# A change to a kernel

A Trainium2 kernel in Tile. Each change is traced through the code before it is run; then its result is given, and at the end why.

## The inputs

From the reference program:

~~~python
D_MODEL = 1024
BATCH = 1
SEQ = 256
DEPTH = 2
A_HEADS = 4
A_DK = 128
A_DV = 128
CONV_K = 4
B_HEADS = 4
B_DK = 128
B_DV = 128
CHUNK = 64
C_HEADS = 16
C_KV_HEADS = 4
C_GROUP = C_HEADS // C_KV_HEADS
C_HD = 64
WINDOW = 128
ROPE_THETA = 10000.0
D_FF = 4 * D_MODEL
PLE_DIM = 256
EPS = 1e-6
N_EVEN = (DEPTH + 1) // 2
N_ODD = DEPTH // 2
A_QK = A_HEADS * A_DK
A_V = A_HEADS * A_DV
B_QK = B_HEADS * B_DK
B_V = B_HEADS * B_DV
A_CONV_CH = 2 * A_QK + A_V
A_COLS = 2 * A_QK + A_V + 2 * A_HEADS + A_V
B_COLS = 2 * B_QK + B_V + 2 * B_HEADS + B_V
IN_COLS = A_COLS + B_COLS
MIX_AB = A_V + B_V
C_Q = C_HEADS * C_HD
C_KV = C_KV_HEADS * C_HD
C_COLS = C_Q + 2 * C_KV
F32 = jnp.float32
MEM_LEN = 256
N_HEADS_GROUP = 4
HEAD_DIM = 64
GROUP_WIDTH = N_HEADS_GROUP * HEAD_DIM
N_GROUPS = 5
MIX_WIDTH = N_GROUPS * GROUP_WIDTH
MLA_Q_RANK = 192
MLA_KV_RANK = 128
MLA_NOPE_DIM = 64
MLA_ROPE_DIM = 32
MLA_QK_DIM = MLA_NOPE_DIM + MLA_ROPE_DIM
DIFF_QK_DIM = HEAD_DIM // 2
MOBA_TOPK = 3
def setup_inputs(seed=0):
    out = dict(first_inputs(seed))
    for name, value in second_inputs(seed + 1).items():
        if name != "x":
            out[name + "_2"] = value
    return out
def setup_inputs(seed=0):
    import zlib
    import numpy as np
    out = dict(_drawn_inputs(seed))
    spreads = {}
    factors = {'i_bias_b': 64.0,
     'attn_norm_2': 3.189,
     'mem_norm_2': 8.0,
     'mla_cq_norm_2': 8.0,
     'mla_ckv_norm_2': 8.0,
     'mla_q_norm_2': 8.0,
     'mla_k_norm_2': 8.0,
     'fox_q_norm_2': 8.0,
     'fox_k_norm_2': 8.0,
     'moba_q_norm_2': 8.0,
     'moba_k_norm_2': 8.0,
     'diff_lambda_2': 5.048,
     'diff_q_norm_2': 8.0,
     'diff_k_norm_2': 8.0,
     'diff_sub_norm_2': 6.961,
     'mem_q_norm_2': 8.0,
     'mem_k_norm_2': 8.0,
     'ffn_conv_b_2': 8.0}
    for name, (base, spread) in spreads.items():
        noise = np.random.default_rng([zlib.crc32(name.encode()), seed]).standard_normal(out[name].shape)
        drawn = base * np.exp(spread * noise) if base else spread * noise
        out[name] = jnp.asarray(drawn.astype(out[name].dtype))
    for name, factor in factors.items():
        out[name] = (out[name] * factor).astype(out[name].dtype)
    return out
~~~

## The kernel

This version passes the check below. Parts that the changes do not touch are left out, as marked.

~~~python
import math
from contextlib import ExitStack
import numpy as np
import concourse.bass as bass
import concourse.tile as tile
from concourse import mybir
from concourse._compat import with_exitstack
F32 = mybir.dt.float32
F32R = mybir.dt.float32r
BF16 = mybir.dt.bfloat16
I32 = mybir.dt.int32
AF = mybir.ActivationFunctionType
OP = mybir.AluOpType
AX = mybir.AxisListType.X
P = 128
D = 1024
EPS = 1e-6
NEG = -1e30
NRAW = 2
NHL = 4
NW2 = 32
NGB = 3
NSM = 64
PARTS = 4
SLACK = 2
AHEAD = 3000
COLS = {}
ROWS = {}
def _put(table, name, width):
    at = sum(w for _, w in table.values())
    table[name] = (at, width)
# ... lines 32 to 41 left out
NCOLS = sum(w for _, w in COLS.values())
_put(ROWS, "freq", 60)
_put(ROWS, "sinks", 16)
for _l in range(2):
    _put(ROWS, f"lam{_l}", 128)
    _put(ROWS, f"sub{_l}", 64)
    _put(ROWS, f"gcq{_l}", 192)
# ... lines 49 to 54 left out
NROWS = sum(w for _, w in ROWS.values())
CF = {}
for _n, _w in (("ident", 128), ("ones", 128), ("triu", 128), ("oneh", 65)):
    _put(CF, _n, _w)
NCF = sum(w for _, w in CF.values())
CB = {}
for _n, _w in (("ident", 128), ("m0", 512), ("m1", 512), ("mc", 512), ("mt", 512), ("mb", 384), ("inv", 7 * 128)):
    _put(CB, _n, _w)
NCB = sum(w for _, w in CB.values())
def _constants():
# ... lines 65 to 69 left out
    def setf(name, v):
        at, w = CF[name]
        f[:, at : at + w] = v
# ... lines 73 to 78 left out
        same = (row // (2 * b)) == (col // (2 * b))
# ... lines 80 to 87 left out
    def setb(name, v):
        at, w = CB[name]
        b[:, at : at + w] = v
    setb("ident", np.eye(P))
    setb("m0", np.tile(tri, (1, 4)))
# ... lines 93 to 97 left out
    setb("mt", np.tile(trit, (1, 4)))
# ... lines 99 to 101 left out
def _tpack(w):
    c = w.shape[1]
    return w.reshape(8, P, c // 256, 256).transpose(2, 1, 0, 3).reshape(c // 256, P, 2048)
def _npack(w, n, kpb):
    k, c = w.shape
    kb = k // P // kpb
    return w.reshape(kb, kpb, P, c // n, n).transpose(3, 0, 2, 1, 4).reshape((c // n) * kb, P, kpb * n)
def layout(x):
    f32 = np.float32
    A = {}
# ... lines 112 to 140 left out
        A[f"wm{l}"] = np.concatenate([uq, x["mla_w_ukv_2"][l]], 1)[None]
        A[f"wk{l}"] = _npack(x["mem_w_kv_2"][l], 512, 4)
        A[f"wo{l}"] = _npack(x["w_o_2"][l], 1024, 2)
        A[f"fg{l}"] = _tpack(x["ffn_w_gate_2"][l])
        A[f"fu{l}"] = _tpack(x["ffn_w_up_2"][l])
        A[f"fd{l}"] = _npack(x["ffn_w_down_2"][l], 1024, 2)
    ng = x["norm_gains"]
    rows = [ng[l, i] for l in range(2) for i in range(4)]
    rows += [x[n][l] for n in ("attn_norm_2", "ffn_norm_2", "mem_norm_2") for l in range(2)]
    rows += [np.concatenate([np.tile(x["norm_a"][0], 4), x["norm_b"][0].reshape(-1)]),
             x["b_qkv_c"][0][:1024], np.concatenate([x["b_qkv_c"][0][1024:], np.zeros(512, f32)]), x["b_o_c"][0]]
    A["gb"] = np.broadcast_to(np.stack(rows, 0)[:, None, :], (len(rows), P, D))
    cols = np.zeros((P, NCOLS), f32)
    def setc(name, v):
        at, wd = COLS[name]
        cols[: v.shape[0], at : at + wd] = v.reshape(v.shape[0], wd)
    setc("conv", x["conv_a"][0].reshape(4, 12, P).transpose(2, 1, 0).reshape(P, 48))
    gb = np.zeros((P, 1), f32)
    gs = np.ones((P, 1), f32)
    for q, b in ((0, x["dt_bias"][0]), (1, x["f_bias_b"][0]), (3, x["i_bias_b"][0])):
        gb[32 * q : 32 * q + 4, 0] = b
    gs[32:64] = -1.0
    al = np.zeros((P, 1), f32)
    al[0:4, 0] = x["a_log"][0]
    setc("gbias", gb)
    setc("gsgn", gs)
    setc("alog", al)
    one = np.ones(64, f32)
    def setk(name, g, n):
        if COLS[name][1] == 1:
            return setc(name, np.tile(g, n))
        z = np.zeros((n, g.size, n), f32)
        for i in range(n):
            z[i, :, i] = g
        setc(name, z.reshape(P, n))
    setk("half", one, 2)
    for l in range(2):
        setc(f"mla_q{l}", np.concatenate([one[:32], x["mla_q_norm_2"][l][32:]]))
        setc(f"mla_k{l}", np.concatenate([one[:32], x["mla_k_norm_2"][l][32:]]))
        for s in ("q", "k"):
            setc(f"fox_{s}{l}", np.concatenate([x[f"fox_{s}_norm_2"][l], one[:1]]))
            m = np.concatenate([one[:16], x[f"moba_{s}_norm_2"][l][16:]])
            setk(f"moba_{s}{l}", m, 2)
            d = np.concatenate([one[:8], x[f"diff_{s}_norm_2"][l][8:]])
            setk(f"diff_{s}{l}", d, 4)
            setk(f"mem_{s}{l}", x[f"mem_{s}_norm_2"][l], 2)
        cw = np.concatenate([x["ffn_conv_w_2"][l], x["ffn_conv_b_2"][l][None]], 0)
        setc(f"fconv{l}", cw.reshape(4, 22, P).transpose(2, 1, 0).reshape(P, 88))
    A["cols"] = cols
    r = np.zeros((NROWS,), f32)
    def setr(name, v):
        at, wd = ROWS[name]
        r[at : at + wd] = v
    fr = [f32(10000.0) ** (-np.arange(32, dtype=f32) / f32(32))]
    for rot in (32, 16, 8):
        fr.append(f32(500000.0) ** (-np.arange(0, rot, 2, dtype=f32) / f32(rot)))
    setr("freq", np.concatenate(fr))
    setr("sinks", x["sinks_c"][0])
    for l in range(2):
        setr(f"lam{l}", x["diff_lambda_2"][l].reshape(-1))
        setr(f"sub{l}", x["diff_sub_norm_2"][l])
        setr(f"gcq{l}", x["mla_cq_norm_2"][l])
        setr(f"gckv{l}", x["mla_ckv_norm_2"][l])
        setr(f"foxb{l}", x["fox_b_f_2"][l])
        for n, wd in (("mla", 32), ("moba", 16), ("diff", 8)):
            for s in ("q", "k"):
                g = x[f"{n}_{s}_norm_2"][l][:wd]
                setr(f"rg_{n}_{s}{l}", g)
                setr(f"rs_{n}_{s}{l}", np.concatenate([g[wd // 2 :], g[: wd // 2]]))
    A["rows"] = np.broadcast_to(r[None], (P, NROWS))
    A["cf"], A["cb"] = _constants()
    return {k: np.ascontiguousarray(v) for k, v in A.items()}
class Op:
    __slots__ = ("eng", "call", "args", "kwargs", "cost", "lag", "preds", "succs", "tiles", "table", "rank", "done")
def _size(ap):
    n = 1
    for s in ap.shape[1:]:
        n *= s
    return n
class Recorder:
    TABLES = {AF.Ln: 1, AF.Sin: 2, AF.Silu: 3}
    LAG = {"pe": {"pe": 0, "act": 197, "dve": 196, "pool": 197, "sp": 1300},
           "act": {"pe": 271, "act": 160, "dve": 142, "pool": 155, "sp": 1300},
           "dve": {"pe": 270, "act": 128, "dve": 127, "pool": 155, "sp": 1300},
           "pool": {"pe": 200, "act": 90, "dve": 69, "pool": 97, "sp": 1300},
           "sp": dict.fromkeys(("pe", "act", "dve", "pool", "sp"), 1600)}
    def __init__(self, nc):
        self.engines = {"pe": nc.tensor, "act": nc.scalar, "dve": nc.vector, "pool": nc.gpsimd, "sp": nc.sync}
        self.ops, self.pools, self.tile_pool, self.seen = [], {}, {}, {}
    def engine(self, name):
        rec = self
        class Engine:
            def __getattr__(self, call):
                return lambda *a, **k: rec.note(name, call, a, k)
        return Engine()
    def new(self, pool, bufs, tile):
        self.pools[pool] = bufs
        self.tile_pool[tile.name] = pool
        return tile
    def box(self, x):
        ap = x if isinstance(x, bass.AP) else x[:, :]
        if ap.space == bass.MemoryType.DRAM:
            return None
        if ap.space == bass.MemoryType.PSUM:
            return ap.name, 0, P, 0, 1
        steps = ap.ap
        row = 1
        for s in ap.tensor.shape[1:]:
            row *= s
        p0, f0 = divmod(ap.offset, row)
        return ap.name, p0, p0 + steps[0][1], f0, f0 + sum((n - 1) * s for s, n in steps[1:]) + 1
    def note(self, eng, call, args, kwargs):
        op = Op()
        op.eng, op.call, op.args, op.kwargs = eng, call, args, kwargs
        op.preds, op.succs, op.tiles = {}, [], []
        op.table = self.TABLES.get(args[2], 0) if call == "activation" and args[2] != AF.Copy else None
        isap = lambda x: hasattr(x, "tensor") or hasattr(x, "tag_meta")
        outs = [kwargs[k] for k in ("out", "accum_out") if k in kwargs and isap(kwargs[k])]
        ins = [v for k, v in kwargs.items() if k not in ("out", "accum_out") and isap(v)]
        rest = [a for a in args if isap(a)]
        if "out" not in kwargs:
            outs.append(rest.pop(0))
        op.cost, op.lag = self.price(op, outs[-1], rest + ins), self.LAG[eng]
        i = len(self.ops)
        for x, write in [(x, False) for x in rest + ins] + [(x, True) for x in outs]:
            b = self.box(x)
            if b is not None:
                self.touch(i, op, b, write)
        self.ops.append(op)
    def touch(self, i, op, b, write):
        name = b[0]
        if name not in self.seen:
            self.seen[name] = ([], [])
        if name not in op.tiles and name in self.tile_pool:
            op.tiles.append(name)
        reads, writes = self.seen[name]
        def meet(o):
            return o[1] < b[2] and b[1] < o[2] and o[3] < b[4] and b[3] < o[4]
        for j, o in writes + reads if write else writes:
            if j != i and meet(o):
                op.preds[j] = True
        if write:
            def kept(o):
                return not (b[1] <= o[1] and o[2] <= b[2] and b[3] <= o[3] and o[4] <= b[4])
            reads[:] = [(j, o) for j, o in reads if kept(o) or j == i]
            writes[:] = [(j, o) for j, o in writes if kept(o)]
            writes.append((i, b))
        else:
            reads.append((i, b))
    def price(self, op, out, ins):
        n = _size(ins[0] if op.call == "tensor_reduce" else out)
        per_row = sum(x.shape[-1] == 1 and len(x.shape) == 2 for x in ins[1:]) if n > 1 else 0
        psum = any(x.space == bass.MemoryType.PSUM for x in ins)
        if op.eng == "pe":
            if op.call == "transpose":
                return 107
            return 0.417 * _size(ins[1]) * (1 if ins[1].dtype in (F32R, BF16) else 4)
        if op.eng == "act":
            return n / 1.2 + (51 if psum else 93) + 93 * (per_row + ("accum_out" in op.kwargs))
        if op.eng == "dve":
            single = op.call in ("tensor_scalar", "tensor_copy") and not psum
            rate = 6.25 if op.call == "reciprocal" else 0.52 if single else 1.04
            return 69 + rate * n + 61 * per_row * (op.call != "tensor_tensor")
        if op.eng == "pool":
            return 38 + 0.82 * n if op.call == "memset" else 170 + 2.5 * n + 66 * per_row
        return 50 + P * 4 * n / 360.0
    def order(self):
        ops = self.ops
        n = len(ops)
        for i, op in enumerate(ops):
            for j in op.preds:
                ops[j].succs.append(i)
        for op in reversed(ops):
            op.rank = op.cost + max((ops[j].rank + op.lag[ops[j].eng] for j in op.succs), default=0.0)
        first, last = {}, {}
        for i, op in enumerate(ops):
            for t in op.tiles:
                first.setdefault(t, i)
                last[t] = i
        left = {}
        for op in ops:
            for t in op.tiles:
                left[t] = left.get(t, 0) + 1
        use = {p: np.zeros(n + 1, np.int32) for p in self.pools}
        pool = self.tile_pool
        for t in first:
            use[pool[t]][first[t] : last[t] + 1] += 1
        for p, u in use.items():
            assert u.max() <= self.pools[p], (p, int(u.max()), self.pools[p])
        slots = {p: [0.0] * b for p, b in self.pools.items()}
        wait = [len(op.preds) for op in ops]
        ready_at = [0.0] * n
        free = {e: 0.0 for e in self.engines}
        table, taken = 0, set()
        avail = {e: [] for e in self.engines}
        for i, op in enumerate(ops):
            if not wait[i]:
                avail[op.eng].append(i)
        p0, gone, out = 0, [False] * n, []
        while len(out) < n:
            best = None
            for e, cand in avail.items():
                pick = None
                limit = p0 + AHEAD
                for i in cand:
                    if i > limit:
                        continue
                    op = ops[i]
                    at = max(free[e], ready_at[i])
                    if pick is not None and at > pick[0] and at > pick[3]:
                        continue
                    ok = True
                    for t in op.tiles:
                        if t not in taken:
                            p = pool[t]
                            if first[t] > p0 and use[p][p0 : first[t]].max() >= self.pools[p]:
                                ok = False
                                break
                            at = max(at, min(slots[p]))
                    if not ok:
                        continue
                    key = (max(at, free[e]), -op.rank)
                    if pick is None or key < pick[1]:
                        pick = (at, key, i, free[e])
                if pick is not None and (best is None or pick[0] < best[0]):
                    best = (pick[0], pick[2])
            at, i = best
            op = ops[i]
            cost = op.cost
            if op.table is not None and op.table != table:
                cost += 1300
                table = op.table
            end = at + cost
            free[op.eng] = end
            avail[op.eng].remove(i)
            gone[i] = True
            out.append((at, i))
            for t in op.tiles:
                p = pool[t]
                if t not in taken:
                    taken.add(t)
                    slots[p].remove(min(slots[p]))
                    use[p][p0 : first[t]] += 1
                left[t] -= 1
                if not left[t]:
                    slots[p].append(end + 150)
                    use[p][p0 : last[t] + 1] -= 1
            for j in op.succs:
                ready_at[j] = max(ready_at[j], end + op.lag[ops[j].eng])
                wait[j] -= 1
                if not wait[j]:
                    avail[ops[j].eng].append(j)
            while p0 < n and gone[p0]:
                p0 += 1
        self.total, self.starts = max(free.values()), {i: at for at, i in out}
        return [i for _, i in out]
    def issue(self):
        for i in self.order():
            op = self.ops[i]
            getattr(self.engines[op.eng], op.call)(*op.args, **op.kwargs)
class Loom:
    def __init__(self):
        self.chains, self.finished, self.busy = [], set(), False
    def spawn(self, chain, key=None):
        self.chains.append((chain, key))
        self.step()
    def step(self):
        if self.busy:
            return
        self.busy = moved = True
        while moved:
            moved = False
            for c in list(self.chains):
                if c not in self.chains:
                    continue
                while True:
                    x = next(c[0], self)
                    if x is Loom:
                        break
                    moved = True
                    if x is self:
                        self.chains.remove(c)
                        self.finished.add(c[1])
                        break
        self.busy = False
    def join(self, *keys):
        self.step()
        assert all(k in self.finished for k in keys), keys
    def drain(self):
        self.step()
        assert not self.chains, [c[1] for c in self.chains]
    def until(self, ready, *keys):
        while not all(k in ready for k in keys):
            yield Loom
@with_exitstack
def program(ctx, tc, A, out, dbg=None):
    nc = tc.nc
    rec = Recorder(nc)
    act, dve, pe, sp, pool = (rec.engine(n) for n in ("act", "dve", "pe", "sp", "pool"))
    uid = [0]
    loom = Loom()
    cpool = ctx.enter_context(tc.tile_pool(name="cpool", bufs=1))
    rawp = ctx.enter_context(tc.tile_pool(name="rawp", bufs=NRAW))
    hlp = ctx.enter_context(tc.tile_pool(name="hlp", bufs=NHL))
    w2p = ctx.enter_context(tc.tile_pool(name="w2p", bufs=NW2))
    gbp = ctx.enter_context(tc.tile_pool(name="gbp", bufs=NGB))
    smp = ctx.enter_context(tc.tile_pool(name="smp", bufs=NSM))
    psp = ctx.enter_context(tc.tile_pool(name="psp", bufs=8, space=bass.MemoryType.PSUM))
    def nm(s):
        uid[0] += 1
        return f"{s}{uid[0]}"
    def w2(a=None, dt=F32):
        t = rec.new("w2", NW2 - SLACK, w2p.tile([P, 512], dt, tag="w2", name=nm("w")))
        return t.rearrange("p (a b) -> p a b", a=a) if a else t[:, :]
    def small(w=32):
        t = rec.new("sm", NSM - SLACK, smp.tile([P, 32], F32, tag="sm", name=nm("s")))
        return t[:, :w]
    def acc():
        return rec.new("ps", 8, psp.tile([P, 512], F32, tag="ps", name=nm("ps")))[:, :]
    def wk(a=None):
        t = acc()
        return t.rearrange("p (a b) -> p a b", a=a) if a else t
    def f(ap):
        return ap.bitcast(F32)
    def fold(ap, a):
        return ap.rearrange("p (a b) -> p a b", a=a)
    def flat(ap):
        return ap.rearrange("p a b -> p (a b)")
    def bc(ap, n):
        s = list(ap.shape)
        return ap.unsqueeze(len(s)).to_broadcast(s + [n])
    def bm(ap, n):
        s = list(ap.shape)
        return ap.unsqueeze(1).to_broadcast([s[0], n] + s[1:])
    def ts(t):
        return slice(t * P, (t + 1) * P)
    def halves(ap):
        return [ap[:, 0:512], ap[:, 512:1024]]
    def dump(name, ap):
        if dbg is not None and name in dbg:
            sp.dma_start(out=dbg[name], in_=ap)
    def dumph(n):
        for t in range(2):
            dump(f"{n}_{t}", h[t])
    cf = cpool.tile([P, NCF], F32, name="cf")
    cb = cpool.tile([P, NCB], BF16, name="cb")
    cols = cpool.tile([P, NCOLS], F32, name="cols")
    rows = cpool.tile([P, NROWS], F32, name="rows")
    pos = cpool.tile([P, 4], I32, name="pos")
    h = [cpool.tile([P, D], F32, name=f"h{t}") for t in range(2)]
    aTh = cpool.tile([P, 8, 256], F32R, name="aTh")
    aTl = cpool.tile([P, 8, 256], F32R, name="aTl")
    def gain(i):
        t = rec.new("gb", NGB, gbp.tile([P, D], F32, tag="gb", name=nm("gb")))
        sp.dma_start(out=t, in_=A["gb"][i])
        return t
    def cfv(n):
        at, w = CF[n]
        return cf[:, at : at + w]
    def cbv(n):
        at, w = CB[n]
        return cb[:, at : at + w]
    def col(n, i=0):
        at, w = COLS[n]
        return cols[:, at + i : at + i + 1]
    def rowv(n):
        at, w = ROWS[n]
        return rows[:, at : at + w]
    ident = cfv("ident")
    identb = cbv("ident")
    def pick(row):
        return ident[:, row : row + 1].to_broadcast([P, P])
    def block(name, i, k, w):
        n = k * w
        raw = rec.new("raw", NRAW, rawp.tile([P, 2048], F32, tag="raw", name=nm("raw")))
        sp.dma_start(out=raw[:, :n], in_=A[name][i])
        hi = rec.new("hi", NHL, hlp.tile([P, 2048], F32R, tag="hi", name=nm("hi")))
        lo = rec.new("lo", NHL, hlp.tile([P, 2048], F32R, tag="lo", name=nm("lo")))
        for j in range(PARTS):
            c = slice(j * n // PARTS, (j + 1) * n // PARTS)
            act.activation(hi[:, c], raw[:, c], AF.Copy)
            dve.tensor_tensor(lo[:, c], raw[:, c], f(hi[:, c]), op=OP.subtract)
        return fold(hi[:, :n], k), fold(lo[:, :n], k)
    def split_into(hi, lo, src):
        act.activation(hi, src, AF.Copy)
        dve.tensor_tensor(lo, src, f(hi), op=OP.subtract)
    def tmm(bank, hi, lo, n=2):
        for j in range(n):
            c = ts(j)
            o = bank[:, j, :]
            for k in range(8):
                pe.matmul(o, hi[:, k, c], aTh[:, k, :], start=(k == 0), stop=False)
                pe.matmul(o, hi[:, k, c], aTl[:, k, :], start=False, stop=False)
                pe.matmul(o, lo[:, k, c], aTh[:, k, :], start=False, stop=(k == 7))
                if k % 4 == 3:
                    loom.step()
    def nmm(banks, a, hi, lo, first, last, n=512):
        for i, b in enumerate(banks):
            pe.matmul(b[:, :n], a[0], hi[:, i * n : (i + 1) * n], start=first, stop=False)
        for i, b in enumerate(banks):
            pe.matmul(b[:, :n], a[0], lo[:, i * n : (i + 1) * n], start=False, stop=False)
        for i, b in enumerate(banks):
            pe.matmul(b[:, :n], a[1], hi[:, i * n : (i + 1) * n], start=False, stop=last)
    def lagged(n, lag):
        return [x for i in range(n + lag) for x in ((i, 0), (i - lag, 1)) if 0 <= x[0] < n]
    def tail_lagged(n, tail):
        s = [(i, t) for i in range(n - tail) for t in range(2)]
        return s + [(i, t) for t in range(2) for i in range(n - tail, n)]
    def stream(name, items, acts, kpb, halves_, n, seq, done, before=None):
# ... lines 550 to 555 left out
        banks, live = {}, {}
# ... lines 557 to 573 left out
    def a_T(t, k):
        return aTh[:, k, ts(t)], aTl[:, k, ts(t)]
    def rsqrt_of(x, w, eng, buf=None):
        new = (lambda: small(w)[: x.shape[0]]) if buf is None else (lambda: buf()[: x.shape[0], :w])
        z, t, q = new(), new(), new()
        dve.tensor_scalar(z.bitcast(I32), x.bitcast(I32), -0.5, 1597463007.0, op0=OP.mult, op1=OP.add)
        c = 3.0 / 8.0
        def xzz():
            if w == 1:
                eng.tensor_scalar(t, z, z, x, op0=OP.mult, op1=OP.mult)
            else:
                eng.tensor_tensor(t, z, z, op=OP.mult)
                eng.tensor_tensor(t, t, x, op=OP.mult)
        def addmul(o, a, s, b):
            if w == 1:
                eng.tensor_scalar(o, a, s, b, op0=OP.add, op1=OP.mult)
            elif eng is dve:
                eng.scalar_tensor_tensor(o, a, s, b, op0=OP.add, op1=OP.mult)
            else:
                p = new()
                eng.tensor_scalar(p, a, s, None, op0=OP.add)
                eng.tensor_tensor(o, p, b, op=OP.mult)
# ... lines 596 to 602 left out
    def rsq(ms, w=1, eng=None):
        x = small(w)
        dve.tensor_scalar(x, ms, EPS, None, op0=OP.add)
        return rsqrt_of(x, w, eng or pool)
    def meansq(srcs, d):
        s = small(len(srcs))
        for i, a in enumerate(srcs):
            act.activation(w2()[:, : a.shape[-1]], a, AF.Square, scale=d ** -0.5, accum_out=s[:, i : i + 1])
        if len(srcs) == 1:
            return s
        o = small(1)
        dve.tensor_tensor(o, s[:, 0:1], s[:, 1:2], op=OP.add)
        return o
    def transposes(srcs):
        b = wk(4)
        for i, s in enumerate(srcs):
            pe.transpose(b[: s.shape[-1], i, :], s, ident)
        return b
    def to_aT(t, q, src):
        b = transposes([src[:, ts(i)] for i in range(4)])
        split_into(aTh[:, 4 * q : 4 * q + 4, ts(t)], aTl[:, 4 * q : 4 * q + 4, ts(t)], b)
    def pair_T(src):
        b = transposes([src[:, ts(i)] for i in range(2)])
        d = w2(4, F32R)
        split_into(d[:, 0:2, :], d[:, 2:4, :], b[:, 0:2, :])
        return lambda j: (d[:, j, :], d[:, 2 + j, :])
    def four_T(src):
        b = transposes([src[:, ts(i)] for i in range(4)])
        hi, lo = w2(4, F32R), w2(4, F32R)
        split_into(hi, lo, b)
        return lambda j: (hi[:, j, :], lo[:, j, :])
    def scaled_T(t, g, r):
        xs = [w2(), w2()]
        for q in range(2):
            dve.tensor_tensor(xs[q], halves(h[t])[q], halves(g)[q], op=OP.mult)
        yield
        for q in range(2):
            to_aT(t, q, xs[q])
        r[t] = rsq(meansq(halves(h[t]), D))
    def normed_T(t, g):
        r = rsq(meansq(halves(h[t]), D))
        xs = [w2(), w2()]
        for q in range(2):
            dve.scalar_tensor_tensor(xs[q], halves(h[t])[q], r, halves(g)[q], op0=OP.mult, op1=OP.mult)
        yield
        for q in range(2):
            to_aT(t, q, xs[q])
# ... lines 650 to 663 left out
    def rope(dst, x, tc_, ts_, nh, half):
        n = 2 * half
        a = fold(w2()[:, : nh * n], nh)
        b = fold(w2()[:, : nh * n], nh)
        dve.tensor_tensor(a, x, bm(tc_, nh), op=OP.mult)
        dve.tensor_tensor(b[:, :, :half], x[:, :, half:], bm(ts_[:, :half], nh), op=OP.mult)
        dve.tensor_tensor(b[:, :, half:], x[:, :, :half], bm(ts_[:, half:], nh), op=OP.mult)
        dve.tensor_tensor(dst, a, b, op=OP.add)
    def scores(t, qT, kT, heads, nk, mask):
        b = wk(len(heads))
        n = len(heads)
        for i, hd in enumerate(heads):
            pe.matmul(b[:, i, :nk], qT(hd)[:, ts(t)], kT(hd)[:, :nk], start=(mask is None or i == 0), stop=(mask is None))
        if mask is not None:
            pe.matmul(flat(b)[:, : n * nk], identb, mask, start=False, stop=True)
        return b
# ... lines 680 to 698 left out
    def flat_T(e, n):
        b = transposes([e[:, ts(i)] for i in range(n)])
        pT = w2(4)
        act.activation(pT[:, :n, :], b[:, :n, :], AF.Copy)
        return pT
# ... lines 704 to 734 left out
    def mixer_ab(end):
# ... lines 736 to 834 left out
        def delta(hp):
            q, k = st["c", hp], st["c", 2 + hp]
            R = st["R"]
# ... lines 838 to 866 left out
            Y = w2(4)
# ... lines 868 to 870 left out
            X = w2(4)
            act.activation(X, b, AF.Copy)
            for lv in range(1, 7):
# ... lines 874 to 885 left out
                if lv < 6:
# ... lines 887 to 891 left out
                    X = xn
                yn = w2(4)
                dve.tensor_tensor(yn, Y, yb, op=OP.subtract)
                Y = yn
# ... lines 896 to 909 left out
            S = w2(4)
# ... lines 911 to 953 left out
        def mlstm(hp):
            yield from loom.until(st, *[(n, t) for n in ("r", "en", "o") for t in range(2)], ("vb", 0, hp), ("vb", 1, hp))
            qb, kb = st["b", hp], st["b", 2 + hp]
            R = st["R"]
# ... lines 958 to 1020 left out
        def b_copy(bi, ps):
            yy = w2(2)
            act.activation(yy, ps, AF.Copy)
            st["b", bi] = yy
# ... lines 1025 to 1053 left out
        def before(it, t):
            j = it[1]
            loom.join(*([("B", j - 2)] if j >= 2 else [("A", j, t)]))
# ... lines 1057 to 1074 left out
            yield
            yield
            b = transposes([flat(y)[:, ts(i)] for i in range(4)])
            for i in range(2):
                if c < 2:
                    act.activation(qT[2 * c + i][:, :, ts(t)], b[:, 2 * i : 2 * i + 2, :], AF.Copy)
                else:
                    for u in range(2):
                        act.activation(kT[u][i][:, :, ts(t)], b[:, 2 * i : 2 * i + 2, :], AF.Copy, scale=col("half", u))
            if c == 2:
                vn[t] = fold(x[:, 256:512], 4)
                return
            for g in (2 * c, 2 * c + 1):
                loom.spawn(attention(t, lambda hd: qT[hd // 4][:, (hd // 2) % 2, :],
                                     lambda hd: kT[hd % 2][hd // 8][:, (hd // 4) % 2, :],
                                     lambda s, hd: vn[s][:, hd // 4, :],
                                     lambda a, g=g: done.__setitem__((g, t), a), 0.125,
                                     [4 * g + i for i in range(4)], rowv("sinks")[:, 4 * g : 4 * g + 4], "mc"), ("C", g, t))
        def nat_done(c, t, banks):
            loom.spawn(prep(c, t, banks[0]), ("prep", c, t))
        items = [(c, 2 * c + i, 4 * i) for c in (2, 0, 1) for i in range(2)]
        stream("w1n", items, a_T, 4, 1, 512, lagged(6, 2), nat_done)
        items = [(0, j, 2 * j) for j in range(4)]
        stream("w1o", items, lambda t, k: done[k // 2, t](k % 2), 2, 2, 512, tail_lagged(4, 2), end,
               lambda it, t: loom.join(("C", it[1], t)))
    def pre_ff1(l, t, banks, g1, g2, r, bias=None):
        if bias is not None:
            m = []
            for q in range(2):
                y = w2()
                dve.tensor_tensor(y, banks[q], halves(bias)[q], op=OP.add)
                m.append(y)
            banks = m
        residual(t, banks, g1)
        yield from scaled_T(t, g2, r)
    def per_layer_input(l):
        pr = w2()
        sp.dma_start(out=pr, in_=A["pT"][l])
        ph, pl = w2(2, F32R), w2(2, F32R)
        split_into(ph, pl, fold(pr, 2))
        pw = [None, None]
        def done(c, t, banks):
            pw[t] = [w2(), w2()]
            for q in range(2):
                act.activation(pw[t][q], banks[q], AF.Copy, scale=0.5)
        stream(f"wp{l}", [(0, 0, 0)], lambda t, k: (ph[:, k, ts(t)], pl[:, k, ts(t)]), 2, 2, 512, [(0, 0), (0, 1)], done)
        return pw
    def ff1(l, r, pw, end):
        down = [[acc(), acc()], [acc(), acc()]]
        n = 16
        def up(u):
            hi, lo = block(f"wu{l}", u, 8, 256)
            ps = wk(2)
            tmm(ps, hi, lo)
            a, sq = w2(2), w2(2)
            hh, hl = w2(2, F32R), w2(2, F32R)
            act.activation(a, ps, AF.Relu)
            dve.tensor_tensor(sq, a, a, op=OP.mult)
            split_into(hh, hl, sq)
            return hh, hl
        def dn(u, hid, w, t):
            for j in range(2):
                nmm(down[t], (hid[0][:, j, ts(t)], hid[1][:, j, ts(t)]), w[0][:, j, :], w[1][:, j, :],
                    u == 0 and j == 0, u == n - 1 and j == 1)
                loom.step()
        prev = up(0)
        for u in range(1, n):
            cur = up(u)
            w = block(f"wd{l}", u - 1, 2, 1024)
            if u < n - 1:
                dn(u - 1, prev, w, 0)
                dn(u - 1, prev, w, 1)
            else:
                w_, prev_ = w, prev
            prev = cur
        w = block(f"wd{l}", n - 1, 2, 1024)
        g3 = gain(4 * l + 3)
        def post(t):
            r2 = small(1)
            dve.tensor_tensor(r2, r[t], r[t], op=OP.mult)
            residual(t, down[t], g3, pre=r2)
            yield
            yield
            for q in range(2):
                to_aT(t, q, halves(h[t])[q])
        for t in range(2):
            dn(n - 2, prev_, w_, t)
            dn(n - 1, prev, w, t)
            loom.spawn(post(t), ("post", l, t))
        def gate_done(c, t, banks):
            loom.spawn(gate(t, banks), ("gate", l, t))
        def gate(t, banks):
            for q in range(2):
                s = w2()
                act.activation(s, banks[q], AF.Tanh, scale=0.5)
                dve.scalar_tensor_tensor(s, s, 1.0, pw[t][q], op0=OP.add, op1=OP.mult)
                hq = halves(h[t])[q]
                dve.tensor_tensor(hq, hq, s, op=OP.add)
            yield from end(t)
        stream(f"wg{l}", [(0, j, 2 * j) for j in range(4)], a_T, 2, 2, 512, lagged(4, 2), gate_done,
               lambda it, t: loom.join(("post", l, t)))
    def headnorm(x, dst, nh, d):
        sq = fold(w2()[:, : nh * d], nh)
        act.activation(sq, x, AF.Square, scale=d ** -0.5)
        ms = small(nh)
        dve.tensor_reduce(ms, sq, axis=AX, op=OP.add)
        r = rsq(ms, nh)
        dve.tensor_tensor(dst, x, bc(r, d), op=OP.mult)
    def pairs_T(t, x, dst, g):
        b = transposes([flat(x[:, 2 * i : 2 * i + 2, :]) for i in range(2)])
        for i, d in enumerate(dst if isinstance(dst, list) else [dst]):
            act.activation(d[:, :, ts(t)], b[:, 0:2, :], AF.Copy, scale=col(g, i))
    def heads_T(t, x, dst, k, g):
        b = transposes([x(i) for i in range(4)])
        for i in range(2):
            act.activation(dst[i][:k, :, ts(t)], b[:k, 2 * i : 2 * i + 2, :], AF.Copy, scale=col(g)[:k])
    def pair_view(T):
        return lambda hd: (T[hd % 2] if isinstance(T, list) else T)[:, hd // 2, :]
    def memory_T(l):
        g = gain(12 + l)
        parts, r = {}, {}
        def chain(t):
            xm, xs = [w2(), w2()], [w2(), w2()]
            for q in range(2):
                sp.dma_start(out=xm[q], in_=A["memx"][t][:, q * 512 : (q + 1) * 512])
                dve.tensor_tensor(xs[q], xm[q], halves(g)[q], op=OP.mult)
            r[t] = rsq(meansq(xm, D))
            yield
            for q in range(2):
                parts[t, q] = four_T(xs[q])
                yield
        for t in range(2):
            loom.spawn(chain(t), ("memT", l, t))
        return parts, r
    def memory(l, parts, r):
        kT, v = [w2(2), w2(2)], {}
        def prep(t, bank):
            x = w2()
            act.activation(x, bank, AF.Copy, scale=r[t])
            kn = w2(8)[:, 0:4, :]
            headnorm(fold(x[:, 0:256], 4), kn, 4, 64)
            v[t] = fold(x[:, 256:512], 4)
            yield
            yield
            pairs_T(t, kn, kT, f"mem_k{l}")
        def done(c, t, banks):
            loom.spawn(prep(t, banks[0]), ("mem", l, t))
        loom.join(("memT", l, 0), ("memT", l, 1))
        stream(f"wk{l}", [(0, 0, 0), (0, 1, 4)], lambda t, k: parts[t, k // 4](k % 4), 4, 1, 512, tail_lagged(2, 2), done)
        return kT, v
    def rope_tables2(l):
        tab = {}
        for n, w, at in (("mla", 32, 32), ("moba", 16, 48), ("diff", 8, 56)):
            for s in ("q", "k"):
                for t in range(2):
                    a = cpool.tile([P, 2 * w], F32, tag=f"tab{n}{s}{t}", name=nm("tab"))
                    hw = w // 2
                    c_, s_ = cos_[t][:, at : at + hw], sin_[t][:, at : at + hw]
                    av = a.rearrange("p (u a b) -> p u a b", u=2, a=2)
                    dve.tensor_tensor(av[:, 0], bm(c_, 2), fold(rowv(f"rg_{n}_{s}{l}"), 2), op=OP.mult)
                    dve.tensor_tensor(av[:, 1], bm(s_, 2), fold(rowv(f"rs_{n}_{s}{l}"), 2), op=OP.mult)
                    dve.tensor_scalar(a[:, w : w + hw], a[:, w : w + hw], -1.0, None, op0=OP.mult)
                    tab[n, s, t] = (a[:, 0:w], a[:, w : 2 * w])
        lv = rowv(f"lam{l}")
        lp, l2, lam = small(), small(2), small(1)
        lq = small()
        dve.tensor_tensor(lp, lv[:, 0:32], lv[:, 32:64], op=OP.mult)
        dve.tensor_tensor(lq, lv[:, 64:96], lv[:, 96:128], op=OP.mult)
        dve.tensor_reduce(l2[:, 0:1], lp, axis=AX, op=OP.add)
        dve.tensor_reduce(l2[:, 1:2], lq, axis=AX, op=OP.add)
        act.activation(l2, l2, AF.Exp)
        lam_t = cpool.tile([P, 1], F32, tag="lam", name=nm("lam"))
        dve.tensor_tensor(lam, l2[:, 0:1], l2[:, 1:2], op=OP.subtract)
        dve.tensor_scalar(lam_t, lam, 0.8 - 0.6 * math.exp(-0.3 * l), None, op0=OP.add)
        return tab, lam_t
    def mixers2(l, r, mem, tab, lam, end):
        lam_init = 0.8 - 0.6 * math.exp(-0.3 * l)
        done, st = {}, {}
        def put(g, t):
            return lambda a: done.__setitem__((g, t), a)
        def group0(t, bank):
            x = w2()
            act.activation(x[:, :356], bank[:, :356], AF.Copy, scale=r[t])
            ms = small(4)
            j = w2()
            act.activation(j[:, 0:192], x[:, 0:192], AF.Square, scale=192 ** -0.5, accum_out=ms[:, 0:1])
            act.activation(j[:, 192:320], x[:, 192:320], AF.Square, scale=128 ** -0.5, accum_out=ms[:, 1:2])
            act.activation(j[:, 320:352], x[:, 320:352], AF.Square, scale=32 ** -0.5, accum_out=ms[:, 2:3])
            rr = rsq(ms[:, 0:3], 3)
            cn = w2()
            pool.memset(cn[:, 192:256], 0.0)
            dve.scalar_tensor_tensor(cn[:, 0:192], x[:, 0:192], rr[:, 0:1], rowv(f"gcq{l}"), op0=OP.mult, op1=OP.mult)
            dve.scalar_tensor_tensor(cn[:, 256:384], x[:, 192:320], rr[:, 1:2], rowv(f"gckv{l}"), op0=OP.mult, op1=OP.mult)
            kr, kr2, fx = small(), small(), small(4)
            dve.tensor_scalar(kr, x[:, 320:352], rr[:, 2:3], None, op0=OP.mult)
            rope(kr2.unsqueeze(1), kr.unsqueeze(1), *tab["mla", "k", t], 1, 16)
            dve.tensor_tensor(fx, x[:, 352:356], rowv(f"foxb{l}"), op=OP.add)
            st["fx", t] = fx
            yield
            yield
            b = transposes([cn[:, ts(i)] for i in range(3)])
            ch, cl = w2(4, F32R), w2(4, F32R)
            split_into(ch[:, 0:3, :], cl[:, 0:3, :], b[:, 0:3, :])
            if t == 0:
                hi, lo = block(f"wm{l}", 0, 1, 1280)
                st["wm"] = hi[:, 0, :], lo[:, 0, :]
                st["qTa"], st["kTa"] = [w2(2), w2(2)], [w2(2), w2(2)]
            hi, lo = st["wm"]
            yield
            qb, kb = wk(), wk()
            for k in range(2):
                c = slice(k * 384, (k + 1) * 384)
                nmm([qb], (ch[:, k, :], cl[:, k, :]), hi[:, c], lo[:, c], k == 0, k == 1, 384)
            nmm([kb], (ch[:, 2, :], cl[:, 2, :]), hi[:, 768:1280], lo[:, 768:1280], True, True)
            q = fold(w2()[:, :384], 4)
            act.activation(q, fold(qb[:, :384], 4), AF.Copy)
            kv = w2(4)
            act.activation(kv, fold(kb, 4), AF.Copy)
            st["va", t] = kv
            q2, k2 = fold(w2()[:, :384], 4), fold(w2()[:, :384], 4)
            ms = small(12)
            sq, sk = fold(w2()[:, :384], 4), fold(w2()[:, :256], 4)
            act.activation(sq[:, :, 0:32], q[:, :, 0:32], AF.Square, scale=32 ** -0.5)
            act.activation(sq[:, :, 32:96], q[:, :, 32:96], AF.Square, scale=0.125)
            act.activation(sk, kv[:, :, 0:64], AF.Square, scale=0.125)
            dve.tensor_reduce(ms[:, 0:4], sq[:, :, 0:32], axis=AX, op=OP.add)
            dve.tensor_reduce(ms[:, 4:8], sq[:, :, 32:96], axis=AX, op=OP.add)
            dve.tensor_reduce(ms[:, 8:12], sk, axis=AX, op=OP.add)
            rr = rsq(ms, 12)
            dve.tensor_tensor(q2[:, :, 0:32], q[:, :, 0:32], bc(rr[:, 0:4], 32), op=OP.mult)
            dve.tensor_tensor(q2[:, :, 32:96], q[:, :, 32:96], bc(rr[:, 4:8], 64), op=OP.mult)
            rope(q2[:, :, 0:32], q2[:, :, 0:32], *tab["mla", "q", t], 4, 16)
            dve.tensor_tensor(k2[:, :, 32:96], kv[:, :, 0:64], bc(rr[:, 8:12], 64), op=OP.mult)
            dve.tensor_copy(k2[:, :, 0:32], bm(kr2, 4))
            yield
            yield
            yield
            qT, kT = st["qTa"], st["kTa"]
            heads_T(t, lambda i: q2[:, i, :], qT, 96, f"mla_q{l}")
            heads_T(t, lambda i: k2[:, i, :], kT, 96, f"mla_k{l}")
            loom.spawn(attention(t, lambda hd: qT[hd // 2][:96, hd % 2, :], lambda hd: kT[hd // 2][:96, hd % 2, :],
                                 lambda s, hd: st["va", s][:, hd, 64:128], put(0, t), 96 ** -0.5, range(4)), (l, 0, t))
        def forget():
            y, e, u, z, ln, lg = (small(8) for _ in range(6))
            for t in range(2):
                dve.tensor_copy(y[:, 4 * t : 4 * t + 4], st["fx", t])
            dve.scalar_tensor_tensor(e, y, -1.0, y, op0=OP.mult, op1=OP.min)
            act.activation(e, e, AF.Exp)
            dve.tensor_scalar(u, e, 1.0, None, op0=OP.add)
            act.activation(ln, u, AF.Ln)
            dve.tensor_scalar(u, u, -1.0, None, op0=OP.add)
            dve.scalar_tensor_tensor(z, u, 0.0, e, op0=OP.is_equal, op1=OP.mult)
            dve.tensor_scalar(u, u, 1e-30, None, op0=OP.max)
            dve.reciprocal(u, u)
            dve.tensor_tensor(ln, ln, e, op=OP.mult)
            dve.tensor_tensor(ln, ln, u, op=OP.mult)
            dve.tensor_tensor(ln, ln, z, op=OP.add)
            dve.scalar_tensor_tensor(lg, y, 0.0, ln, op0=OP.min, op1=OP.subtract)
            yield
            yield
            b = wk()
            pe.matmul(b[:, 0:4], cfv("triu"), lg[:, 0:4], start=True, stop=True)
            pe.matmul(b[:, 4:8], cfv("triu"), lg[:, 4:8], start=True, stop=False)
            pe.matmul(b[:, 4:8], cfv("ones"), lg[:, 0:4], start=False, stop=True)
            c = small(8)
            dve.tensor_scalar(c, b[:, 0:8], -8.0, None, op0=OP.mult)
            st["decay"] = c
        def foxqk(t, bank):
            yield from loom.until(st, "decay")
            x, sq = w2(8), w2(8)
            act.activation(x, fold(bank, 8), AF.Copy, scale=r[t])
            act.activation(sq, x, AF.Square, scale=0.125)
            ms = small(8)
            dve.tensor_reduce(ms, sq, axis=AX, op=OP.add)
            rr = rsq(ms, 8)
            qa, ka = w2(4), w2(4)
            pool.memset(qa[:, :, 65:128], 0.0)
            pool.memset(ka[:, :, 65:128], 0.0)
            pool.memset(qa[:, :, 64:65], 1.0)
            dve.tensor_tensor(qa[:, :, 0:64], x[:, 0:4, :], bc(rr[:, 0:4], 64), op=OP.mult)
            dve.tensor_tensor(ka[:, :, 0:64], x[:, 4:8, :], bc(rr[:, 4:8], 64), op=OP.mult)
            dve.tensor_copy(ka[:, :, 64], st["decay"][:, 4 * t : 4 * t + 4])
            if t == 0:
                st["qTf"], st["kTf"] = [w2(2), w2(2)], [w2(2), w2(2)]
            yield
            yield
            heads_T(t, lambda i: qa[:, i, :], st["qTf"], 128, f"fox_q{l}")
            heads_T(t, lambda i: ka[:, i, :], st["kTf"], 128, f"fox_k{l}")
        def foxv_memq(t, bank):
            x = w2(8)
            act.activation(x, fold(bank, 8), AF.Copy, scale=r[t])
            st["vf", t] = x
            qm = w2(8)[:, 0:4, :]
            headnorm(x[:, 4:8, :], qm, 4, 64)
            if t == 0:
                st["qTm"] = w2(2)
            yield
            yield
            pairs_T(t, qm, st["qTm"], f"mem_q{l}")
            yield from loom.until(loom.finished, (l, "p", 0, t))
            qT, kT = st["qTf"], st["kTf"]
            loom.spawn(attention(t, lambda hd: qT[hd // 2][:, hd % 2, :], lambda hd: kT[hd // 2][:, hd % 2, :],
                                 lambda s, hd: st["vf", s][:, hd, :], put(1, t), 0.125, range(4)), (l, 1, t))
            yield from loom.until(loom.finished, ("mem", l, 0), ("mem", l, 1))
            loom.spawn(attention(t, pair_view(st["qTm"]), pair_view(mem[0]), lambda s, hd: mem[1][s][:, hd, :], put(4, t),
                                 0.125, range(4), causal=False), (l, 4, t))
        def mobaqk(t, bank):
            x, y = w2(8), w2(8)
            act.activation(x, fold(bank, 8), AF.Copy, scale=r[t])
            headnorm(x, y, 8, 64)
            rope(y[:, 0:4, 0:16], y[:, 0:4, 0:16], *tab["moba", "q", t], 4, 8)
            rope(y[:, 4:8, 0:16], y[:, 4:8, 0:16], *tab["moba", "k", t], 4, 8)
            if t == 0:
                st["qTo"], st["kTo"] = w2(2), [w2(2), w2(2)]
            yield
            yield
            yield
            pairs_T(t, y[:, 0:4, :], st["qTo"], f"moba_q{l}")
            pairs_T(t, y[:, 4:8, :], st["kTo"], f"moba_k{l}")
            yield from loom.until(st, ("vo", t))
            loom.spawn(attention(t, pair_view(st["qTo"]), pair_view(st["kTo"]), lambda s, hd: st["vo", s][:, hd, :],
                                 put(2, t), 0.125, range(4)), (l, 2, t))
        def values(t, bank):
            x = w2(8)
            act.activation(x, fold(bank, 8), AF.Copy, scale=r[t])
            st["vo", t] = x
            yield from loom.until(loom.finished, (l, "p", 4, t))
            loom.spawn(differential(t), (l, 3, t))
        def diffqk(t, bank):
            x, y = w2(16), w2(16)
            act.activation(x, fold(bank, 16), AF.Copy, scale=r[t])
            headnorm(x, y, 16, 32)
            rope(y[:, 0:8, 0:8], y[:, 0:8, 0:8], *tab["diff", "q", t], 8, 4)
            rope(y[:, 8:16, 0:8], y[:, 8:16, 0:8], *tab["diff", "k", t], 8, 4)
            if t == 0:
                st["qTd"], st["kTd"] = w2(2), [w2(2) for _ in range(4)]
# ... lines 1411 to 1417 left out
        def differential(t):
# ... lines 1419 to 1422 left out
            for g in range(4 // per):
# ... lines 1424 to 1430 left out
                rv = rd[:, :nh].rearrange("p (a b) -> p a b", b=2)
                dve.tensor_scalar(rv[:, :, 1], rv[:, :, 1], lam, None, op0=OP.mult)
                pm = w2()
                for i in range(per):
# ... lines 1435 to 1458 left out
        def done0(c, t, banks):
            loom.spawn(group0(t, banks[0]), (l, "g0", t))
        stream(f"wi0{l}", [(0, 0, 0), (0, 1, 4)], a_T, 4, 1, 356, lagged(2, 1), done0)
        preps = {4: diffqk, 3: values, 0: foxqk, 1: foxv_memq, 2: mobaqk}
        def done1(c, t, banks):
            loom.spawn(preps[c](t, banks[0]), (l, "p", c, t))
        items = [(c, 2 * c + i, 4 * i) for c in (4, 3, 0, 1, 2) for i in range(2)]
        spawned = []
        def before1(it, t):
            if it[0] == 3 and not spawned:
                spawned.append(1)
                loom.join((l, "g0", 0), (l, "g0", 1))
                loom.spawn(forget(), (l, "forget"))
# ... lines 1472 to 1497 left out
        def dn(u, hid, w, t):
            for j in range(2):
                nmm(down[t], (hid[0][:, j, ts(t)], hid[1][:, j, ts(t)]), w[0][:, j, :], w[1][:, j, :],
                    u == 0 and j == 0, u == n - 1 and j == 1)
                loom.step()
# ... lines 1503 to 1517 left out
    def tables():
        posf = cpool.tile([P, 4], F32, name="posf")
# ... lines 1520 to 1525 left out
        for t in range(2):
# ... lines 1527 to 1535 left out
            cs = cpool.tile([P, 128], F32, name=f"rt{t}")
# ... lines 1537 to 1542 left out
            tb = cpool.tile([P, 128], F32, name=f"rc{t}")
# ... lines 1544 to 1564 left out
    def out0(c, t, banks):
        if t == 0:
            g1.append(gain(1))
            g2.append(gain(2))
        loom.spawn(pre_ff1(0, t, banks, g1[0], g2[0], r), ("pre", 0, t))
# ... lines 1570 to 1575 left out
    def into1(t):
        if t == 0:
            gc.append(gain(4))
        yield from scaled_T(t, gc[0], rc)
# ... lines 1580 to 1584 left out
    def out1(c, t, banks):
        if t == 0:
            gbo.append(gain(17))
            g1.append(gain(5))
            g2.append(gain(6))
        loom.spawn(pre_ff1(1, t, banks, g1[0], g2[0], r, gbo[0]), ("pre", 1, t))
# ... lines 1591 to 1596 left out
    def into2(t):
        if t == 0:
            gi.append(gain(8))
        yield from scaled_T(t, gi[0], ri)
    memT = memory_T(0)
    ff1(1, r, pw, into2)
    mem = memory(0, *memT)
    tab, lam = rope_tables2(0)
    loom.drain()
    dumph("f1")
    for l in range(2):
        gf = []
        def out2(c, t, banks):
            if t == 0:
                gf.append(gain(10 + l))
            loom.spawn(to_ff2(t, banks), ("pre2", l, t))
        def to_ff2(t, banks):
            for q in range(2):
                hq = halves(h[t])[q]
                dve.tensor_tensor(hq, banks[q], hq, op=OP.add)
            yield from normed_T(t, gf[0])
        mixers2(l, ri, mem, tab, lam, out2)
        if l == 0:
            memT = memory_T(1)
# ... lines 1621 to 1625 left out
        def after(t, banks):
            for q in range(2):
                hq = halves(h[t])[q]
                dve.tensor_tensor(hq, banks[q], hq, op=OP.add)
                if l == 1:
                    sp.dma_start(out=out[t][:, q * 512 : (q + 1) * 512], in_=hq)
            if l == 0:
                if t == 0:
                    gi.append(gain(9))
                yield from scaled_T(t, gi[0], ri)
        ff2(l, after)
        if l == 0:
            tab, lam = rope_tables2(1)
        loom.drain()
        dumph(f"t{l}")
    with tc.manual_schedule():
        rec.issue()
def kernel(**inputs):
    import concourse.bacc as _bacc
# ... lines 1645 to 1647 left out
    for name, a in layout({k: np.asarray(v) for k, v in inputs.items()}).items():
        arrays[f"in_{name}"] = a
        aps[name] = nc.dram_tensor(f"in_{name}", a.shape, mybir.dt.from_np(a.dtype), kind="ExternalInput").ap()
    out = nc.dram_tensor("out_0_dram", (2, P, D), F32, kind="ExternalOutput").ap()
    with tile.TileContext(nc) as tc:
        program(tc, aps, out)
    r = _run(nc, [arrays], core_ids=[0])
    return r.results[0]["out_0_dram"].reshape(1, 256, D)
~~~

## The check

Each version is built for the chip and then run in the instruction-level simulator with its race detector on. The run must end, and the outputs must be finite and agree with the reference within bounds. A version can fail by a data race, a semaphore race, a deadlock, NaN or inf, wrong values, a read of memory that it has not written, or a refusal by the build. The simulator fills memory that was never written with NaN and refuses most reads of bytes that still belong to an earlier tile. Tile gives a tile its slot at its first write; tiles of one tag take their slots in the order in which the code first writes them, while other ready work may be reordered; a deadlock over slots is found when the kernel is built. The race detector takes semaphore waits and drains, with what follows from them, as order. Queue order serves between TensorE's matmuls and transposes, except in the row-tile case below; on another engine it does not order a compute instruction's write after an earlier compute instruction's read, whatever the distance. It also counts as data races, when nothing orders them, two engines on one PSUM bank and 32-partition quadrant, reads included; two matmuls from different row tiles of one tiling mode into one bank and quadrant; and two Pool instructions in which different Q7 cores both read or both write the same 16 partitions, the cores being counted from each operand's start partition. A wait on an engine's compute instruction covers its earlier compute instructions. Most reads of SBUF or PSUM bytes last written under another tensor's name are refused, padding included.

## Change 1, to the kernel above

~~~diff
--- before.py
+++ after.py
@@ -293,8 +293,8 @@
         psum = any(x.space == bass.MemoryType.PSUM for x in ins)
         if op.eng == "pe":
             if op.call == "transpose":
-                return 107
-            return 0.417 * _size(ins[1]) * (1 if ins[1].dtype in (F32R, BF16) else 4)
+                return 109
+            return 2 + 0.417 * _size(ins[1]) * (1 if ins[1].dtype in (F32R, BF16) else 4)
         if op.eng == "act":
             return n / 1.2 + (51 if psum else 93) + 93 * (per_row + ("accum_out" in op.kwargs))
         if op.eng == "dve":
~~~

### Trace

1. The diff has one hunk, inside `Recorder.price`. For `op.eng == "pe"`, a `transpose` is priced 109 instead of 107, and a matmul is priced `2 + 0.417 * size * factor` instead of without the 2. It touches no tile, bank, semaphore, tag, shape or operand directly. It alters only the numbers that `order()` uses.

2. Where does the price go? `note` stores it in `op.cost`. `order()` reads it in two places: `op.rank = op.cost + max(...)`, and `cost = op.cost` followed by `end = at + cost`. `end` feeds `free`, `ready_at` and `slots`. The numbers never reach an instruction: `issue` calls `getattr(self.engines[op.eng], op.call)(*op.args, **op.kwargs)`. The change can therefore alter only the order in which the same instructions are emitted.

3. Sample values: a matmul with 512 F32R columns goes from 213.5 to 215.5, and one with 256 columns from 106.8 to 108.8. An F32 moving operand of 128 columns goes from 213.5 to 215.5. The Trainium skill's tensor page gives a warm gap of N/2.4 plus about 2.5 ns, so the values are plausible. All stay positive floats, and the return type is unchanged. The expression parses: `2 + 0.417 * _size(ins[1]) * (1 if ... else 4)` keeps the product grouped before the sum.

4. Can a new order break a data dependence? An op enters `avail` only when `wait[j]` reaches zero, that is, after every pred has been issued. `touch` adds preds for a read against overlapping writes, and for a write against overlapping writes and reads. Accumulating matmuls write the same box, so each is chained to its predecessor. For PSUM the box is `ap.name, 0, P, 0, 1`, the whole bank, so two groups in one bank, such as `b[:, 0:4]` and `b[:, 4:8]` in `forget`, keep their recorded order and `start=True` cannot move between them. The order of writes within a bank, and of reads against writes, is fixed whatever the costs.

5. Does `kept` drop an edge that matters? A removed write or read lies wholly inside the newer write's box, and the newer write has taken it as a pred. A later access that met the removed box also meets the newer one, so the order follows by transitivity. This does not depend on price.

6. Are semaphores affected? The kernel writes none; the layer below generates them from the instruction stream it receives. Every emitted stream is a topological order of the same graph, so each read still follows its intended write. Two engines on one bank are serialised by the same tracking.

7. Could slots deadlock under the new order? A tile not yet taken passes only if `first[t] > p0 and use[p][p0 : first[t]].max() >= self.pools[p]` is false. `use` holds, over recorded positions, the tiles live in recorded order plus those taken early. When a tile is taken early, `use[p][p0 : first[t]] += 1` reserves it. The op at `p0` itself has `first[t] > p0` false for its new tiles, and all its preds have been issued, so it is always eligible. Hence `best` is not None on any trip, and `at, i = best` cannot fail.

8. Does a real slot exist when a tile is first written? The reservation keeps live tiles at or below the pool number at each point, given `assert u.max() <= self.pools[p]`, which uses only `first` and `last` and no cost. For `w2` the number is 30 against 32 buffers, and for `sm` 62 against 64. For `ps` it is 8 against 8, `raw` 2, `hi` and `lo` 4, `gb` 3: no slack there.

9. Is `slots[p].remove(min(slots[p]))` ever called on an empty list? Tiles taken and not finished number at most `use[p][p0]`: each covers p0, since an issued tile with ops left has `last >= p0` and was extended down to the p0 of its taking. An op's new tile with `first <= p0` is already counted there. With `use` at most the pool size, a free entry remains. `min(slots[p])` at the check follows the same bound.

10. Could slots released out of order defeat the build? A tile's release depends on its accessors. When a new tile is first written, the emitted prefix has completed every accessor of enough older tiles, so each wait points backwards in the emitted order. Such waits form no cycle. If slots rotate strictly rather than freely, a long-lived tile could matter in zero-slack pools. The printed code does not show that rotation, and the given allocation is at first write from the free ones.

11. Do first writes of one tag have to follow code order? The code order the builder sees is the issued order, since `tile()` only names a tile and `issue` calls the engines under `manual_schedule`. That order is consistent with itself.

12. Reads of unwritten padding: `fold(w2()[:, :n])` regions and the transposed `b[: s.shape[-1]]` parts have the same writers, and rows 96 to 127 of `b` are excluded by `b[:k, ...]`. An order change leaves which bytes are written before a read intact, through the preds.

13. Could values shift? Activation tables are chosen by the function in each activation, and reordering ACT ops does not change results. Accumulation order within a bank is chained. Results stay identical.

14. The omitted parts (`stream`, `attention`, `delta` and others) go through the same recorder. The riskiest effect is a different interleaving of first writes in the zero-slack `ps` pool, closed by the `use[p][p0 : first[t]].max() >= self.pools[p]` test. The forecast is that the version passes.

Verdict before the run: it passes the check (chance of passing: 95 in 100).

### Result

The version deadlocked.

~~~text
DeadlockException: Deadlock detected!
Tile raw1954_2043 (needed by I-10652, InstDMACopy from kernel.py::400) is waiting for a slot of tag 'raw' of pool 'rawp' (bufs=2); all of that tag's slots are held by raw1887_1976, raw1990_2079.
Tile tab2184_2273 (needed by I-10513, InstTensorTensor from kernel.py::400) is waiting for a slot of tag 'tabmobaq0' of pool 'cpool' (bufs=1); all of that tag's slots are held by tab1366_1455.
If the tiles on a line above must be live at the same time, raise bufs= for their tag or give some of them another tag.
  line 1652, in kernel: with tile.TileContext(nc) as tc:
~~~

## Trying a fix

`tab2184` needs the only `tabmobaq0` buffer, still held by `tab1366`, the layer-0 table. Both come from `cpool.tile` in `rope_tables2`, but bypass `rec.new`. `touch` tracks different names, so the new write gets no edge to the old reads, and `order` applies no slot test. With `AHEAD = 3000`, the new prices evidently put I-10513 ahead of a `rope` read of `tab1366` on the in-order DVE: a cycle. `raw1954` waiting for `raw1887` and `raw1990` is likely the follow-on, since the `lo` subtractions queue on DVE too. The repriced `transpose` and matmul lines exposed this. A repair can make `order` hold each new table until the old one's accesses are issued. `lam` has the same slip. Per-layer tags would cost scarce SBUF; `rec.new` costs none.

~~~diff
--- before.py
+++ after.py
@@ -1228,5 +1228,5 @@
             for s in ("q", "k"):
                 for t in range(2):
-                    a = cpool.tile([P, 2 * w], F32, tag=f"tab{n}{s}{t}", name=nm("tab"))
+                    a = rec.new(f"tab{n}{s}{t}", 1, cpool.tile([P, 2 * w], F32, tag=f"tab{n}{s}{t}", name=nm("tab")))
                     hw = w // 2
                     c_, s_ = cos_[t][:, at : at + hw], sin_[t][:, at : at + hw]
@@ -1244,5 +1244,5 @@
         dve.tensor_reduce(l2[:, 1:2], lq, axis=AX, op=OP.add)
         act.activation(l2, l2, AF.Exp)
-        lam_t = cpool.tile([P, 1], F32, tag="lam", name=nm("lam"))
+        lam_t = rec.new("lam", 1, cpool.tile([P, 1], F32, tag="lam", name=nm("lam")))
         dve.tensor_tensor(lam, l2[:, 0:1], l2[:, 1:2], op=OP.subtract)
         dve.tensor_scalar(lam_t, lam, 0.8 - 0.6 * math.exp(-0.3 * l), None, op0=OP.add)
~~~

Twelve table tags and `lam` become recorder pools of one slot. A layer-1 tile is taken only after every recorded access to its layer-0 namesake has been issued, so its wait points backwards. SBUF use is unchanged. The new assertion `u.max() <= 1` needs the layer-0 reads recorded before `rope_tables2(1)`; the attention results must exist before the output projection, so that should hold. The remaining risk is another ordering fault in left-out code, exposed by the new order. Chance of passing: 88 in 100.

The patched version passed the check.

The run confirms that one recorder slot per reused tag removes the deadlock and that `u.max() <= 1` holds for these pools; the patched version was not run on a chip. The patch cures the fault and keeps the new prices. It gives up no usable overlap, since each tag has one buffer. No run tested the `lam` hunk alone. That attention precedes the output projection, and that SBUF is scarce, rested partly on left-out lines.

## Why change 1 failed

A tile that reuses a tag can be written only when a buffer of that tag is free, so no access of the tile that holds the needed buffer may wait, in a queue or through other waits, behind the new tile's first write. An emitted order that places every access of the old tile before that write is safe. Here the tables are written and read by `rope` on the DVE queue, so the order on that queue decides. This follows from the slot rule given with the check. `order()` enforces it only for tiles that passed through `rec.new`. Before the change, neither a recorded edge from the old tile's accesses nor a slot test protected the tables and `lam`: the order that the old costs happened to give was safe. With a capacity of one recorded, the slot test protects them under any prices.

On a chip. The build stops while the instructions are being ordered, so no program exists and nothing reaches a chip.

The trace in hindsight. Steps 8 and 10 went wrong, and with them the forecast of step 14. Steps 4 and 5 hold for the recorded data edges, and steps 7 and 9 for registered tiles, but a topological order of that graph is not thereby safe for slots. Step 8 listed `w2`, `sm`, `ps`, `raw`, `hi`, `lo` and `gb` without asking which tiles never enter `rec.new`. Step 10 claimed that each slot wait points backwards; for `tab...` and `lam` nothing in `order()` ensured it. Step 14 then named `ps` as the riskiest place, which the slot test covers.

The exposure could be read from the printed code: `touch` appends a tile only if `name in self.tile_pool`, only `new` fills that table, and `rope_tables2`, called for both layers, took its tiles straight from `cpool`. That the new costs cross the line could not be read off easily. The patched version extends to these tiles the bound that steps 7 and 9 had argued.

To carry over. When a change alters the costs of a scheduler that reorders recorded operations, list every tile whose tag is reused and check that each is registered with the scheduler's slot test; a reused tag outside it, with fewer buffers than tiles, with no data edges that already put the old tile's accesses before the new tile's first write, and with that write recorded within the scheduler's window (here `AHEAD`) of those accesses, is safe only by the order that the costs happen to give.
